# A change to a kernel

A Trainium2 kernel in Tile. Each change is traced through the code before it is run; then its result is given, and at the end why.

## The reference

~~~python
import jax, jax.numpy as jnp
from jax import lax
import numpy as np
D_MODEL = 1024
BATCH = 1
SEQ = 2048
DEPTH = 1
CHUNK = 64
Q_BLOCK = 128
NORM_EPS = 1e-6
MASK_VALUE = -1e30
TINY = 1e-30
MIX_WIDTH = D_MODEL
HGRN_HEADS = 4
HGRN_WIDTH = MIX_WIDTH // 4
HGRN_KEY_DIM = HGRN_WIDTH // HGRN_HEADS
HGRN_VAL_DIM = HGRN_WIDTH // HGRN_HEADS
POOL_WINDOWS = (2, 4, 8, 16)
POOL_GROUPS = len(POOL_WINDOWS)
POOL_WIDTH = MIX_WIDTH // 4
POOL_GROUP_DIM = POOL_WIDTH // POOL_GROUPS
FOX_HEADS = 8
FOX_WIDTH = MIX_WIDTH // 2
FOX_HEAD_DIM = FOX_WIDTH // FOX_HEADS
IN_WIDTHS = (HGRN_WIDTH, HGRN_WIDTH, HGRN_WIDTH, HGRN_WIDTH,
             POOL_WIDTH, POOL_WIDTH,
             FOX_WIDTH, FOX_WIDTH, FOX_WIDTH, FOX_WIDTH, FOX_HEADS)
IN_WIDTH = int(sum(IN_WIDTHS))
IN_SPLIT_POINTS = tuple(int(v) for v in np.cumsum(IN_WIDTHS)[:-1])
kernel_name = "hybrid_hgrn2_pool_fox_stream_encoder"
def _rmsnorm(x, g):
    xf = x.astype(jnp.float32)
    y = xf * lax.rsqrt(jnp.mean(xf * xf, axis=-1, keepdims=True) + NORM_EPS)
    return (y * g.astype(jnp.float32)).astype(x.dtype)
def _hgrn2_chunkwise(q, k, v, log_f):
    B, T, H, dk = q.shape
    dv = v.shape[-1]
    n = T // CHUNK
    def to_chunks(a):
        return a.astype(jnp.float32).reshape(B, n, CHUNK, H, a.shape[-1]).transpose(1, 0, 3, 2, 4)
    qc, kc, vc, gc = to_chunks(q), to_chunks(k), to_chunks(v), to_chunks(log_f)
    pos = jnp.arange(CHUNK)
    causal = (pos[:, None] >= pos[None, :])[:, :, None]
    causal_f = causal.astype(jnp.float32)
    def step(S, inp):
        qi, ki, vi, gi = inp
        b = jnp.cumsum(gi, axis=2)
        diff = b[:, :, :, None, :] - b[:, :, None, :, :]
        decay = jnp.exp(jnp.where(causal, diff, 0.0)) * causal_f
        attn = jnp.einsum('bhtd,bhsd,bhtsd->bhts', qi, ki, decay)
        o = (jnp.einsum('bhts,bhsv->bhtv', attn, vi)
             + jnp.einsum('bhtd,bhdv->bhtv', qi * jnp.exp(b), S))
        b_last = b[:, :, -1, :]
        S = (jnp.exp(b_last)[..., None] * S
             + jnp.einsum('bhsd,bhsv->bhdv', ki * jnp.exp(b_last[:, :, None, :] - b), vi))
        return S, o
    S0 = jnp.zeros((B, H, dk, dv), jnp.float32)
    _, o = lax.scan(step, S0, (qc, kc, vc, gc))
    return o.transpose(1, 0, 3, 2, 4).reshape(B, T, H, dv)
def _multiscale_pool(u):
    B, T, _ = u.shape
    uf = u.astype(jnp.float32).reshape(B, T, POOL_GROUPS, POOL_GROUP_DIM)
    cs = jnp.pad(jnp.cumsum(uf, axis=1), ((0, 0), (1, 0), (0, 0), (0, 0)))
    t = jnp.arange(T, dtype=jnp.float32)
    outs = []
    for g, w in enumerate(POOL_WINDOWS):
        c = cs[:, :, g]
        upper = c[:, 1:]
        lower = jnp.pad(c[:, :T + 1 - w], ((0, 0), (w - 1, 0), (0, 0)))
        count = jnp.minimum(t + 1.0, float(w))[None, :, None]
        outs.append((upper - lower) / count - uf[:, :, g])
    return jnp.stack(outs, axis=2)
def _forgetting_attention(q, k, v, log_f):
    B, T, H, D = q.shape
    c = jnp.cumsum(log_f, axis=1).transpose(0, 2, 1)
    scale = D ** -0.5
    outs = []
    for i in range(T // Q_BLOCK):
        q0, q1 = i * Q_BLOCK, (i + 1) * Q_BLOCK
        s = jnp.einsum('bqhd,bkhd->bhqk', q[:, q0:q1], k[:, :q1]).astype(jnp.float32) * scale
        mask = (q0 + jnp.arange(Q_BLOCK))[:, None] >= jnp.arange(q1)[None, :]
        bias = jnp.where(mask, c[:, :, q0:q1, None] - c[:, :, None, :q1], 0.0)
        p = jax.nn.softmax(jnp.where(mask, s + bias, MASK_VALUE), axis=-1)
        outs.append(jnp.einsum('bhqk,bkhd->bqhd', p.astype(v.dtype), v[:, :q1]))
    return jnp.concatenate(outs, axis=1)
def setup_inputs(seed: int = 0) -> dict:
    key = jax.random.key(seed)
    ks = jax.random.split(key, 11)
    f32 = jnp.float32
    x = jax.random.normal(ks[0], (BATCH, SEQ, D_MODEL), f32)
    lower_bounds = jax.random.normal(ks[1], (DEPTH, HGRN_WIDTH), f32)
    pre_norm_g = 1.0 + 0.05 * jax.random.normal(ks[2], (DEPTH, D_MODEL), f32)
    w_in = jax.random.normal(ks[3], (DEPTH, D_MODEL, IN_WIDTH), f32) * D_MODEL ** -0.5
    hgrn_norm_g = 1.0 + 0.05 * jax.random.normal(ks[4], (DEPTH, HGRN_WIDTH), f32)
    fox_f_bias = jax.random.uniform(ks[5], (DEPTH, FOX_HEADS), f32, minval=1.0, maxval=4.0)
    pool_w = jax.random.normal(ks[6], (DEPTH, POOL_GROUPS, POOL_GROUP_DIM, POOL_GROUP_DIM), f32) * POOL_GROUP_DIM ** -0.5
    pool_scale = jax.random.uniform(ks[7], (DEPTH, POOL_WIDTH), f32, minval=0.5, maxval=1.5)
    w_out = jax.random.normal(ks[8], (DEPTH, MIX_WIDTH, D_MODEL), f32) * MIX_WIDTH ** -0.5
    post_norm_g = 1.0 + 0.05 * jax.random.normal(ks[9], (DEPTH, D_MODEL), f32)
    return {"x": x, "lower_bounds": lower_bounds, "pre_norm_g": pre_norm_g, "w_in": w_in,
            "hgrn_norm_g": hgrn_norm_g, "fox_f_bias": fox_f_bias, "pool_w": pool_w,
            "pool_scale": pool_scale, "w_out": w_out, "post_norm_g": post_norm_g}
def reference(x, lower_bounds, pre_norm_g, w_in, hgrn_norm_g, fox_f_bias, pool_w, pool_scale, w_out, post_norm_g):
    B, T, _ = x.shape
    p = jax.nn.softmax(lower_bounds.astype(jnp.float32), axis=0)
    lbs = jnp.cumsum(p, axis=0) - p[0]
    for l in range(DEPTH):
        h = _rmsnorm(x, pre_norm_g[l])
        proj = jnp.einsum('btd,de->bte', h, w_in[l])
        q_a, f_a, i_a, g_a, u_b, g_b, q_c, k_c, v_c, g_c, f_c = jnp.split(proj, IN_SPLIT_POINTS, axis=-1)
        lb = lbs[l]
        z = f_a.astype(jnp.float32)
        f_gate = lb + (1.0 - lb) * jax.nn.sigmoid(z)
        log_f_a = jnp.log(jnp.maximum(f_gate, TINY))
        k_a = (1.0 - lb) * jax.nn.sigmoid(-z)
        hshape = (B, T, HGRN_HEADS, HGRN_KEY_DIM)
        o_a = _hgrn2_chunkwise(jax.nn.silu(q_a).reshape(hshape), k_a.reshape(hshape),
                               i_a.reshape(B, T, HGRN_HEADS, HGRN_VAL_DIM), log_f_a.reshape(hshape))
        o_a = _rmsnorm(o_a, hgrn_norm_g[l].reshape(HGRN_HEADS, HGRN_VAL_DIM)).reshape(B, T, HGRN_WIDTH)
        o_a = o_a.astype(x.dtype) * jax.nn.silu(g_a)
        pooled = _multiscale_pool(u_b)
        o_b = jnp.einsum('btgc,gcd->btgd', pooled, pool_w[l].astype(jnp.float32)).reshape(B, T, POOL_WIDTH)
        o_b = (o_b * pool_scale[l].astype(jnp.float32)).astype(x.dtype) * jax.nn.silu(g_b)
        log_f_c = jax.nn.log_sigmoid((f_c + fox_f_bias[l]).astype(jnp.float32))
        fshape = (B, T, FOX_HEADS, FOX_HEAD_DIM)
        o_c = _forgetting_attention(q_c.reshape(fshape), k_c.reshape(fshape), v_c.reshape(fshape), log_f_c)
        o_c = o_c.reshape(B, T, FOX_WIDTH).astype(x.dtype) * jax.nn.silu(g_c)
        mixed = jnp.concatenate([o_a, o_b, o_c], axis=-1)
        y = jnp.einsum('bte,ed->btd', mixed, w_out[l])
        x = x + _rmsnorm(y, post_norm_g[l])
    return x
_drawn_inputs = setup_inputs
def setup_inputs(seed=0):
    import zlib
    import numpy as np
    out = dict(_drawn_inputs(seed))
    spreads = {}
    factors = {}
    for name, (base, spread) in spreads.items():
        noise = np.random.default_rng([zlib.crc32(name.encode()), seed]).standard_normal(out[name].shape)
        drawn = base * np.exp(spread * noise) if base else spread * noise
        out[name] = __import__('jax').numpy.asarray(drawn.astype(out[name].dtype))
    for name, factor in factors.items():
        out[name] = (out[name] * factor).astype(out[name].dtype)
    return out
~~~

## The kernel

This version passes the check below. Parts that the changes do not touch are left out, as marked.

~~~python
import math
from contextlib import ExitStack
import concourse.bass as bass
import concourse.tile as tile
from concourse import mybir
from concourse.bass import ds, ts
from concourse.masks import make_identity
from concourse._compat import with_exitstack
F16 = mybir.dt.float16
BF16 = mybir.dt.bfloat16
F32 = mybir.dt.float32
I32 = mybir.dt.int32
I8 = mybir.dt.int8
AF = mybir.ActivationFunctionType
ALU = mybir.AluOpType
AX = mybir.AxisListType
PSUM = bass.MemoryType.PSUM
T = 2048
D = 1024
P = 128
NT = T // P
KC = D // P
GT = 512
NG = T // GT
EPS = 1e-6
TINY = 1e-30
SW = 256.0
SH = 16.0
INV = 1.0 / (SW * SH)
SM = 16.0
SV = 16.0
LEVELS = (64, 32, 16, 8, 4, 2)
WK = 2
NQ = 4
LEAD = 6
LAG = 3
GCPRE = 8
RATE = 0.67
POOL_LV = (64, 32, 16, 8, 4, 2)
LOGP = math.log(256.0)
NEG = -1e30
QA, FA, IA, GA, UB, GB, QC, KCOL, VC, GC, FC = (
    0, 256, 512, 768, 1024, 1280, 1536, 2048, 2560, 3072, 3584)
@with_exitstack
def kernel_body(
    ctx: ExitStack,
    tc: tile.TileContext,
    x, lower_bounds, pre_norm_g, w_in, hgrn_norm_g, fox_f_bias,
    pool_w, pool_scale, w_out, post_norm_g,
    out,
):
    nc = tc.nc
    V, S, G, PE = nc.vector, nc.scalar, nc.gpsimd, nc.tensor
    xf = x[0]
    outf = out[0]
    win = w_in[0]
    wout = w_out[0]
    cp = ctx.enter_context(tc.tile_pool(name="cp", bufs=1))
    spool = ctx.enter_context(tc.tile_pool(name="spool", bufs=3))
    S.preload_act_table_set("natural_log_exp_and_others")
    idf = cp.tile([P, P], F32, tag="idf", name="idf")
    make_identity(nc, idf)
    cneg = cp.tile([P, 8], F32, tag="cneg", name="cneg")
    G.memset(cneg, -0.5)
    g256 = cp.tile([P, KC], F32, tag="g256", name="g256")
    nc.scalar.dma_start(g256, pre_norm_g.rearrange("o (k p) -> p (o k)", p=P), allow_slow_non_contiguous=True)
    V.tensor_scalar(g256, g256, SW, None, op0=ALU.mult)
    fcs = cp.tile([P, NT, 8], F32, tag="fcs", name="fcs")
    chi = cp.tile([P, P], F16, tag="chi", name="chi")
    clo = cp.tile([P, P], F16, tag="clo", name="clo")
    biasg = cp.tile([P, NG, P], F32, tag="biasg", name="biasg")
    cref8 = cp.tile([P, NG, 8], F32, tag="cref8", name="cref8")
    qh_d = tc.dram_tile([4, P, T], F16, name="qh_d")
    ql_d = tc.dram_tile([4, P, T], F16, name="ql_d")
    kh_d = tc.dram_tile([4, P, T], F16, name="kh_d")
    kl_d = tc.dram_tile([4, P, T], F16, name="kl_d")
    na_d = tc.dram_tile([T, 256], F32, name="na_d")
    gc_d = tc.dram_tile([T, 512], F32, name="gc_d")
# ... lines 79 to 85 left out
    hpool = phA.enter_context(tc.tile_pool(name="hpool", bufs=1, reuse_waits="tile"))
    wpool = phA.enter_context(tc.tile_pool(name="wpool", bufs=3, reuse_waits="tile"))
    phP = ExitStack()
    psA = phP.enter_context(tc.tile_pool(name="psA", bufs=1, space=PSUM, reuse_waits="tile"))
    hTh = hpool.tile([P, KC, T], F16, tag="hTh", name="hTh")
    hTl = hpool.tile([P, KC, T], F16, tag="hTl", name="hTl")
    def pj(name):
        return psA.tile([P, 512], F32, tag="pj", name=name, bufs=2)
    def pm(name):
        return psA.tile([P, 512], F32, tag="pm", name=name, bufs=6)
    def load_w(segs, name, pool=None, hi_eng=None):
        n = sum(w for _, w in segs)
        pool = pool or wpool
        wh = pool.tile([P, KC, n], F16, tag="wh", name=f"wh_{name}")
        wl = pool.tile([P, KC, n], F16, tag="wl", name=f"wl_{name}")
        for q in range(KC // WK):
            st = wpool.tile([P, WK, n], F32, tag="wst", name=f"wst_{name}_{q}", bufs=3)
# ... lines 103 to 107 left out
            for kk in range(WK):
                k = q * WK + kk
                if hi_eng is None:
                    S.activation(wh[:, k, :], st[:, kk, :], AF.Copy, bias=0.0, scale=g256[:, k:k + 1])
                else:
                    hi_eng.tensor_scalar(wh[:, k, :], st[:, kk, :], g256[:, k:k + 1], 1.0, op0=ALU.mult, op1=ALU.mult)
                V.scalar_tensor_tensor(wl[:, k, :], st[:, kk, :], g256[:, k:k + 1], wh[:, k, :],
                                       op0=ALU.mult, op1=ALU.subtract)
        return wh, wl
    def proj_cm(ps, w, c0, g):
        wh, wl = w
        tok = ds(g * GT, GT)
        i = 0
        for a, b in ((wh, hTh), (wl, hTh), (wh, hTl)):
            for k in range(KC):
                PE.matmul(ps, a[:, k, c0:c0 + P], b[:, k, tok], start=i == 0, stop=i == 3 * KC - 1)
                i += 1
    def proj_tm(ps, w, c0, n, t):
        wh, wl = w
        tok = ds(t * P, P)
        i = 0
        for k in range(KC):
            for a, b in ((hTh, wh), (hTh, wl), (hTl, wh)):
                PE.matmul(ps, a[:, k, tok], b[:, k, c0:c0 + n], start=i == 0, stop=i == 3 * KC - 1)
                i += 1
    def x_load(xpool, t, tag="xt"):
        xt = (xpool if tag == "xt" else ap).tile([P, D], F32, tag=tag, name=f"xt{t}", bufs=1 if tag == "xt" else 2)
        nc.sync.dma_start(xt, xf[t * P:(t + 1) * P, :])
        ss = xpool.tile([P, 4], F32, tag="ss", name=f"ss{t}", bufs=2)
        xh = xpool.tile([P, D], F16, tag="xh", name=f"xh{t}", bufs=2)
        xl = xpool.tile([P, D], F16, tag="xl", name=f"xl{t}", bufs=2)
        S.activation(xh.bitcast(BF16), xt, AF.Square, bias=0.0, scale=1.0, accum_out=ss[:, 0:1])
        V.tensor_scalar(ss[:, 1:2], ss[:, 0:1], 1.0 / (D * SH * SH), EPS / (SH * SH),
                        op0=ALU.mult, op1=ALU.add)
        G.tensor_tensor(ss[:, 2:3], ss[:, 1:2], cneg[:, 0:1], op=ALU.pow)
        S.activation(xh, xt, AF.Copy, bias=0.0, scale=ss[:, 2:3])
        V.scalar_tensor_tensor(xl, xt, ss[:, 2:3], xh, op0=ALU.mult, op1=ALU.subtract)
        tok = ds(t * P, P)
# ... lines 146 to 148 left out
    ap = xs.enter_context(tc.tile_pool(name="apool", bufs=2, side="right", reuse_waits="tile"))
    def tok_i(t, wi, va):
        tt = t % 4
        pi = pj(f"pi{t}")
        proj_tm(pi[:, :264], wi, 0, 264, t)
        S.activation(va[:, tt, :], pi[:, :256], AF.Copy, bias=0.0, scale=INV)
        S.activation(fcs[:, t, :], pi[:, 256:264], AF.Copy, bias=0.0, scale=INV)
    def t512(tag, nm, bufs=2):
        return ap.tile([P, GT], F32, tag=tag, name=nm, bufs=bufs)
    def tmp(nm):
        return t512("tmp", nm, 4)
    def hgrn_f(g, ct, wf):
# ... lines 161 to 164 left out
        S.activation(E, pf, AF.Abs, bias=0.0, scale=INV)
        S.activation(z, pf, AF.Copy, bias=0.0, scale=INV)
        S.activation(E, E, AF.Exp, bias=0.0, scale=-1.0)
        S.activation(E, E, AF.Ln, bias=1.0, scale=1.0)
# ... lines 169 to 171 left out
        S.activation(z, z, AF.Exp, bias=0.0, scale=1.0)
        k = t512("k", f"k{u}")
        G.tensor_scalar(k, z, lbt[:, 4 + ct:5 + ct], 1.0, op0=ALU.mult, op1=ALU.mult)
        V.tensor_scalar(E, sg, -43.0, None, op0=ALU.max)
        S.activation(E, E, AF.Exp, bias=0.0, scale=-1.0)
        S.activation(E, E, AF.Ln, bias=lbt[:, 4 + ct:5 + ct], scale=lbt[:, 2 + ct:3 + ct])
        V.tensor_tensor(E, E, sg, op=ALU.add)
        V.tensor_scalar(E, E, lbt[:, 6 + ct:7 + ct], None, op0=ALU.max)
        b = t512("b", f"b{u}")
        V.tensor_tensor_scan(b, d0, E, initial=0.0, op0=ALU.mult, op1=ALU.add)
# ... lines 182 to 186 left out
        S.activation(k_d, lfo, AF.Exp, bias=0.0, scale=-1.0)
        S.activation(q_d, lfo, AF.Exp, bias=0.0, scale=1.0)
# ... lines 189 to 192 left out
        S.activation(kk, kk, AF.Exp, bias=0.0, scale=1.0)
        G.tensor_tensor(kk, kk, k, op=ALU.mult)
        e = t512("qhat", f"qhat{u}")
        S.activation(e, b, AF.Exp, bias=0.0, scale=1.0)
        el = ap.tile([P, 4], F32, tag="el", name=f"el{u}", bufs=2)
        V.tensor_copy(el, e.rearrange("p (n t) -> p n t", t=P)[:, :, P - 1])
        return dict(k=k, b=b, qd=q_d, kd=k_d, kk=kk, qh=e, el=el)
    def hgrn_q(g, ct, wq, f):
# ... lines 201 to 205 left out
        S.activation(th, th, AF.Exp, bias=0.0, scale=-1.0)
        V.tensor_scalar(th, th, 1.0, None, op0=ALU.add)
        V.reciprocal(th, th)
        qs = t512("qs", f"qs{u}")
# ... lines 210 to 213 left out
    def hgrn_unit(g, ct, feats, va):
# ... lines 215 to 217 left out
        at = ap.tile([P, 2, 4, P], F32, tag="at", name=f"at{u}", bufs=2)
        for hh in range(2):
            r = ds(64 * hh, 64)
            pd = pm(f"pd{u}_{hh}")
            for tt in range(4):
                tok = ds(tt * P, P)
                PE.matmul(pd[:, tok], f["kd"][r, tok], f["qd"][r, tok], start=tt == 0, stop=tt == 3, skip_group_check=True)
            V.tensor_tensor(at[:, hh], pd.rearrange("p (t s) -> p t s", t=4),
                            mdiag.unsqueeze(1).to_broadcast([P, 4, P]), op=ALU.mult)
        pk = pm(f"pk{u}")
        for tt in range(4):
            PE.transpose(pk[:, tt * P:(tt + 1) * P], f["kk"][:, tt * P:(tt + 1) * P], idf)
        khT = t512("khT", f"khT{u}", 1)
        S.activation(khT, pk, AF.Copy, bias=0.0, scale=1.0)
        yield "B"
        for li, h in enumerate(LEVELS):
            X = t512("X", f"X{u}_{h}", 4)
            Z = Zs[zc[0] % NZ]
# ... lines 236 to 239 left out
            mid = bv[:, :, 0, h - 1:h].to_broadcast([P, n, h])
            E1 = G if h in POOL_LV else V
            E1.tensor_tensor(Xv[:, :, 1, :], bv[:, :, 1, :], mid, op=ALU.subtract)
            E1.tensor_tensor(Xv[:, :, 0, :], mid, bv[:, :, 0, :], op=ALU.subtract)
# ... lines 244 to 253 left out
            for tt in range(4):
                PE.matmul(plv[:, tt].rearrange("p u c -> p (u c)"), X[:, tt * P:(tt + 1) * P], Z[:, tt].rearrange("p u c -> p (u c)"),
                          start=tt == 0, stop=tt == 3, skip_group_check=True)
            nb = 64 // h
            for hh in range(2):
# ... lines 259 to 261 left out
            if li == 1:
                pu = pm(f"pu{u}")
                for tt in range(4):
                    PE.matmul(pu[:, tt * P:(tt + 1) * P], khT[:, tt * P:(tt + 1) * P], va[:, tt, ct * P:(ct + 1) * P],
                              start=tt == 0, stop=tt == 3, skip_group_check=True)
                olds = []
                for tt in range(4):
# ... lines 269 to 276 left out
            if li == 3:
                po = pm(f"po{u}")
                for tt in range(4):
                    PE.matmul(po[:, tt * P:(tt + 1) * P], f["qh"][:, tt * P:(tt + 1) * P], olds[tt], start=tt == 0, stop=False,
                              skip_group_check=True)
            if li % 2 == 1:
                yield "L"
        for tt in range(4):
            for hh in range(2):
                c = 64 * hh
                PE.matmul(po[:, tt * P + c:tt * P + c + 64], at[:, hh, tt, :], va[:, tt, ct * P + c:ct * P + c + 64],
                          start=False, stop=(tt == 3 and hh == 1), skip_group_check=True)
        sq = tmp(f"sq{u}")
        S.activation(sq, po, AF.Square, bias=0.0, scale=1.0)
        rs = ap.tile([P, 16], F32, tag="rs", name=f"rs{u}", bufs=2)
# ... lines 292 to 297 left out
        nc.sync.dma_start(na_d[g * GT:(g + 1) * GT, ct * P:(ct + 1) * P].rearrange("(t p) c -> p t c", p=P),
                          ma.rearrange("p (t c) -> p t c", t=4))
        yield "D"
    def split(pool, src, scale, nm, n=GT):
        hi = pool.tile([P, GT], F16, tag="sph", name=f"{nm}h")[:, :n]
        lo = pool.tile([P, GT], F16, tag="spl", name=f"{nm}l")[:, :n]
        S.activation(hi, src, AF.Copy, bias=0.0, scale=scale)
        if scale == 1.0:
            V.tensor_tensor(lo, src, hi, op=ALU.subtract)
        else:
            V.scalar_tensor_tensor(lo, src, scale, hi, op0=ALU.mult, op1=ALU.subtract)
        return hi, lo
    def store_cm(src, ct, g):
        for v, dst in zip(split(spool, src, 1.0, f"mb{ct}_{g}_"), (bh_d, bl_d)):
            nc.sync.dma_start(dst[4 * g:4 * g + 4, :, ct, :].rearrange("t p c -> p t c"),
                              v.rearrange("p (t c) -> p t c", t=4))
    def store_tm(src, slot, g):
        for v, dst in zip(split(spool, src, 1.0, f"mx{slot}_{g}_"), (mh_d, ml_d)):
            nc.sync.dma_start(dst[g * GT:(g + 1) * GT, slot * P:(slot + 1) * P].rearrange("(t p) c -> p t c", p=P),
                              v.rearrange("p (t c) -> p t c", t=4))
    def kq_chunk(nm, half, c, g, w, hd, ld):
        ps = pj(f"p{nm}{half}{c}{g}")
        proj_cm(ps, w, c * P, g)
        hi, lo = split(spool, ps, INV, f"{nm}{half}{c}{g}")
        ct = 2 * half + c
        nc.sync.dma_start(hd[ct, :, g * GT:(g + 1) * GT], hi)
        nc.sync.dma_start(ld[ct, :, g * GT:(g + 1) * GT], lo)
    def kq_blocks():
        todo = [("k", KCOL, 1, kh_d, kl_d), ("q", QC, 0, qh_d, ql_d), ("q", QC, 1, qh_d, ql_d)]
        ws = [load_w([(todo[0][1] + 256, 256)], "k1")]
        yield
        for n, (nm, base, half, hd, ld) in enumerate(todo):
            if n + 1 < len(todo):
                nx = todo[n + 1]
                ws.append(load_w([(nx[1] + 256 * nx[2], 256)], f"{nx[0]}{nx[2]}"))
            else:
                ws.append(load_w([(GA, 256)], "ga"))
            for c in range(2):
                for g in range(NG):
                    kq_chunk(nm, half, c, g, ws[n], hd, ld)
                    yield
        state["wga"] = ws[-1]
    xstk = ExitStack()
    gwp = xstk.enter_context(tc.tile_pool(name="gwp", bufs=1, side="right", reuse_waits="tile"))
    xpool = xstk.enter_context(tc.tile_pool(name="xpool", bufs=2, side="right", reuse_waits="tile"))
    units = [(g, ct) for g in range(NG) for ct in range(2)]
    def new_tokens(g):
        return ap.tile([P, 4, 256], F32, tag="va", name=f"va{g}", bufs=2)
# ... lines 346 to 356 left out
    lbt = ap.tile([P, 8], F32, tag="lbt", name="lbt", bufs=1)
    nc.sync.dma_start(lbt[:, 0:2], lower_bounds.rearrange("o (c p) -> p (o c)", p=P), allow_slow_non_contiguous=True)
    lb_e = ap.tile([P, 2], F32, tag="lb_e", name="lb_e", bufs=1)
    V.tensor_tensor(lb_e, lbt[:, 0:2], lbt[:, 0:2], op=ALU.subtract)
    S.activation(lb_e, lb_e, AF.Exp, bias=0.0, scale=1.0)
    lb_r = ap.tile([P, 2], F32, tag="lb_r", name="lb_r", bufs=1)
# ... lines 363 to 365 left out
    V.tensor_scalar(lbt[:, 4:6], lbt[:, 2:4], -1.0, 1.0, op0=ALU.mult, op1=ALU.add)
    V.tensor_scalar(lb_e, lbt[:, 2:4], 2.0 ** -50, None, op0=ALU.max)
    V.tensor_scalar(lb_r, lbt[:, 2:4], TINY, 2.0 ** -50, op0=ALU.max, op1=ALU.min)
    S.activation(lb_e, lb_e, AF.Ln, bias=0.0, scale=1.0)
    S.activation(lb_r, lb_r, AF.Ln, bias=0.0, scale=2.0 ** 50)
    V.tensor_tensor(lbt[:, 6:8], lb_e, lb_r, op=ALU.add)
    d0 = ap.tile([P, GT], F32, tag="d0", name="d0", bufs=1)
    G.memset(d0, 1.0)
    G.memset(d0.rearrange("p (n t) -> p n t", t=P)[:, :, 0:1], 0.0)
    odd = ap.tile([P, 2], F32, tag="odd", name="odd", bufs=1)
# ... lines 376 to 378 left out
    for h in LEVELS:
        m = ap.tile([P, 64], I8, tag=f"m{h}", name=f"m{h}", bufs=1)
# ... lines 381 to 387 left out
    mdiag = ap.tile([P, P], F32, tag="mdiag", name="mdiag", bufs=1)
# ... lines 389 to 395 left out
    idh = cp.tile([P, P], F16, tag="idh", name="idh")
    V.tensor_copy(idh, idf)
    idb = cp.tile([P, P], BF16, tag="idb", name="idb")
    V.tensor_copy(idb, idf)
    negq = cp.tile([P, P], BF16, tag="negq", name="negq")
# ... lines 401 to 403 left out
    negk = cp.tile([P, P], BF16, tag="negk", name="negk")
# ... lines 405 to 407 left out
    NS = 5
    Sst, Scur = [], [0, 0]
    for ct in range(2):
        Sst.append([])
        for i in range(NS):
            s0 = ap.tile([P, P], F32, tag=f"S{ct}_{i}", name=f"S{ct}_{i}", bufs=1)
            V.memset(s0, 0.0)
            Sst[ct].append(s0)
    NZ = 3
    Zs = []
    for i in range(NZ):
        z = ap.tile([P, 4, 2, 64], F32, tag=f"Z{i}", name=f"Z{i}", bufs=1)
# ... lines 420 to 427 left out
    x_load(xpool, 7)
    prev = None
    kq = None
    for n, (g, ct) in enumerate(units):
        nxt = units[n + 1] if n + 1 < len(units) else None
        def fill(j):
            if ct == 0 and g + 1 < NG:
# ... lines 435 to 440 left out
            elif ct == 1:
                if j % 2 == 0:
                    kq_chunk("k", 0, j // 2, g, wk0, kh_d, kl_d)
                elif g + 2 < NG:
                    x_load(xpool, 4 * (g + 2) + 2 + j // 2)
            else:
                next(kq)
        gen = hgrn_unit(g, ct, feats, toks[g])
        if n == 5:
            kq = kq_blocks()
            next(kq)
        if nxt:
            feats[nxt] = hgrn_f(nxt[0], nxt[1], wf)
        else:
            next(kq)
        if prev:
            next(prev)
        if nxt:
            hgrn_q(nxt[0], nxt[1], wq, feats[nxt])
        else:
            next(kq)
        next(gen)
        fill(0)
        fill(1)
        next(gen)
        fill(2)
        next(gen)
        fill(3)
        next(gen)
        prev = gen
    next(kq)
    next(kq)
    next(prev)
    xstk.close()
    xs.close()
    vp = ctx.enter_context(tc.tile_pool(name="vp", bufs=1, side="right", reuse_waits="tile"))
    Vt = vp.tile([P, NT, 8, 130], F16, tag="Vt", name="Vt")
    G.memset(Vt[:, :, :, 64:65], SV)
    K2, KA = [None] * NG, [None] * NG
    for c in range(2):
        K2[c] = vp.tile([P, 8, GT], F16, tag=f"K2_{c}", name=f"K2_{c}")
        KA[c] = vp.tile([P, 8, GT], F16, tag=f"KA_{c}", name=f"KA_{c}")
    QMs, QQs, QBs = [], [], []
    for i in range(NQ):
        qm = vp.tile([P, GT], F16, tag=f"QM{i}", name=f"QM{i}")
        G.memset(qm[64:68], 256.0)
        G.memset(qm[64:66], 0.0)
        qb = vp.tile([P, GT], F16, tag=f"QB{i}", name=f"QB{i}")
        G.memset(qb[64:68], 0.0)
        QMs.append(qm)
        QBs.append(qb)
        QQs.append(vp.tile([P, GT], F16, tag=f"QQ{i}", name=f"QQ{i}"))
    bs = ExitStack()
    fp = bs.enter_context(tc.tile_pool(name="fpool", bufs=1, side="right", reuse_waits="tile"))
    def fgates():
        fb = fp.tile([P, 8], F32, tag="fb", name="fb")
        nc.sync.dma_start(fb, fox_f_bias[0:1, :].to_broadcast([P, 8]))
        iot = fp.tile([P, P], I32, tag="iot", name="iot")
        G.iota(iot, pattern=[[1, P]], base=P, channel_multiplier=-1)
        V.tensor_scalar(iot, iot, 7, None, op0=ALU.bitwise_and)
        dlt = fp.tile([P, P], F32, tag="dlt", name="dlt")
        V.tensor_scalar(dlt, iot, 0, None, op0=ALU.is_equal)
        A0 = fp.tile([P, P], F32, tag="A0", name="A0")
        G.affine_select(out=A0, in_=dlt, pattern=[[1, P]], compare_op=ALU.is_ge, fill=0.0, base=-8, channel_multiplier=-1)
        V.tensor_tensor(fcs, fcs, fb.unsqueeze(1).to_broadcast([P, NT, 8]), op=ALU.add)
        fz = fcs.rearrange("p n h -> p (n h)")
        ea = fp.tile([P, P], F32, tag="ea", name="ea")
        S.activation(ea, fz, AF.Abs, bias=0.0, scale=1.0)
        S.activation(ea, ea, AF.Exp, bias=0.0, scale=-1.0)
        S.activation(ea, ea, AF.Ln, bias=1.0, scale=1.0)
        V.scalar_tensor_tensor(ea, fz, 0.0, ea, op0=ALU.min, op1=ALU.subtract)
        Bs, Ls = [], []
        for g in range(NG):
            Bg = fp.tile([P, P], F32, tag=f"B{g}", name=f"B{g}")
            G.affine_select(out=Bg, in_=dlt, pattern=[[0, P]], compare_op=ALU.is_ge, fill=0.0,
                            base=32 * g - 1, channel_multiplier=-1)
            Lg = fp.tile([P, P], F32, tag=f"L{g}", name=f"L{g}")
# ... lines 518 to 520 left out
        ones = fp.tile([P, P], F32, tag="ones", name="ones")
        G.memset(ones, 1.0)
        yield
        p1 = pm("fT")
        PE.transpose(p1[:, :P], ea, idf)
        lfT = fp.tile([P, P], F32, tag="lfT", name="lfT")
        V.tensor_copy(lfT, p1[:, :P])
        cw = fp.tile([P, P], F32, tag="cw", name="cw")
        V.tensor_tensor_scan(cw, ones, lfT, initial=0.0, op0=ALU.mult, op1=ALU.add)
        totb = fp.tile([P, P], F32, tag="totb", name="totb")
        V.tensor_scalar(totb, ones, cw[:, P - 1:P], None, op0=ALU.mult)
        yield
        pdl = pm("dl")
        pcr = pm("cr")
        for g in range(NG):
            PE.matmul(pdl[:, g:g + 1], Ls[g], totb[:, 0:1], start=g == 0, stop=g == NG - 1, skip_group_check=True)
            PE.matmul(pcr[:, 8 * g:8 * g + 8], totb, Bs[g][:, 0:8], start=g == 0, stop=g == NG - 1, skip_group_check=True)
        dl = fp.tile([P, NG], F32, tag="dl", name="dl")
        V.tensor_copy(dl, pdl[:, :NG])
        V.tensor_scalar(cref8.rearrange("p g h -> p (g h)"), pcr[:, :32], 8.0, None, op0=ALU.mult)
        crs = []
        for g in range(NG):
            cr = fp.tile([P, P], F32, tag=f"crel{g}", name=f"crel{g}")
            V.tensor_scalar(cr, cw, dl[:, g:g + 1], None, op0=ALU.add)
            crs.append(cr)
        c32 = fp.tile([P, P], F32, tag="c32", name="c32")
        V.tensor_scalar(c32, crs[0], -1.0 / 32, None, op0=ALU.mult)
        V.tensor_copy(chi, c32)
        V.tensor_tensor(clo, c32, chi, op=ALU.subtract)
        for i, src in enumerate((chi, clo)):
            nc.sync.dma_start(c_d[i].rearrange("h (t c) -> t h c", c=P), src)
        yield
        pb = pm("pbias")
        for g in range(NG):
            PE.transpose(pb[:, g * P:(g + 1) * P], crs[g], idf)
        V.tensor_scalar(biasg.rearrange("p g c -> p (g c)"), pb, -1.0, LOGP, op0=ALU.mult, op1=ALU.add)
        yield
    fg = fgates()
    i = 0
    for _ in kq:
        if i % 3 == 0:
            next(fg, None)
        i += 1
    for _ in fg:
        pass
    bs.close()
    bp = bs.enter_context(tc.tile_pool(name="bpool", bufs=2, side="right", reuse_waits="tile"))
    pscl = bp.tile([P, 2], F32, tag="pscl", name="pscl", bufs=1)
    nc.sync.dma_start(pscl, pool_scale.rearrange("o (c p) -> p (o c)", p=P), allow_slow_non_contiguous=True)
    V.tensor_scalar(pscl, pscl, SM * INV * 0.5, None, op0=ALU.mult)
    def kload(c):
        G.memset(KA[c][64:68], 256.0)
        tok = ds(c * GT, GT)
        nc.sync.dma_start(KA[c][66:68], c_d[:, :, tok])
        nc.sync.dma_start(KA[c][0:64], kh_d[:, :, tok].rearrange("c (e p) t -> p (c e) t", p=64))
        nc.sync.dma_start(K2[c][0:64], kh_d[:, :, tok].rearrange("c (e p) t -> p (c e) t", p=64))
        nc.sync.dma_start(K2[c][64:128], kl_d[:, :, tok].rearrange("c (e p) t -> p (c e) t", p=64))
    def v_block(half):
        w = load_w([(VC + 256 * half, 256)], f"v{half}") if half else wv0
        for t in range(NT):
            ps = pj(f"pv{half}_{t}")
            proj_tm(ps[:, :256], w, 0, 256, t)
            pv = ps[:, :256].rearrange("p (h d) -> p h d", d=64)
            vh = Vt[:, t, 4 * half:4 * half + 4, 0:64]
            S.activation(vh, pv, AF.Copy, bias=0.0, scale=INV * SV)
            V.scalar_tensor_tensor(Vt[:, t, 4 * half:4 * half + 4, 65:129], pv, INV * SV, vh, op0=ALU.mult, op1=ALU.subtract)
            yield
    def pool_block(wu, wgb):
        later = None
        for ct in range(2):
            pw = bp.tile([P, P], F32, tag="pw", name=f"pw{ct}", bufs=2)
            V.memset(pw, 0.0)
            for q in range(2):
                nc.sync.dma_start(pw[64 * q:64 * q + 64, 64 * q:64 * q + 64], pool_w[0, 2 * ct + q])
            wins = (2, 4) if ct == 0 else (8, 16)
            cor = bp.tile([P, 16], F32, tag="cor", name=f"cor{ct}", bufs=2)
            G.iota(cor, pattern=[[1, 16]], base=1, channel_multiplier=0, allow_small_or_imprecise_dtypes=True)
            invw = bp.tile([P, 1], F32, tag="invw", name=f"invw{ct}", bufs=2)
            for q in range(2):
# ... lines 600 to 602 left out
            V.reciprocal(cor, cor)
            carry = None
            for g in range(NG):
                pu = pj(f"pu{ct}{g}")
                proj_cm(pu, wu, ct * P, g)
                ut = bp.tile([P, 16 + GT], F32, tag="ut", name=f"ut{ct}{g}", bufs=2)
                if g == 0:
                    V.memset(ut[:, 0:16], 0.0)
                else:
                    V.tensor_copy(ut[:, 0:16], carry[:, GT:GT + 16])
                S.activation(ut[:, 16:], pu, AF.Copy, bias=0.0, scale=INV)
                carry = ut
                cur, n = ut, 16 + GT
                accs = {}
                wd = 1
                while wd < wins[1]:
                    nx = bp.tile([P, 16 + GT], F32, tag=f"acc{wd.bit_length() % 2}", name=f"acc{ct}{g}_{wd}", bufs=1)
# ... lines 620 to 624 left out
                po = bp.tile([P, GT], F32, tag="po", name=f"po{ct}{g}", bufs=2)
# ... lines 626 to 633 left out
                gt = bp.tile([P, GT], F32, tag="gtb", name=f"gtb{ct}{g}", bufs=2)
# ... lines 635 to 638 left out
                def later(ct=ct, g=g, po=po, gt=gt, pw=pw):
                    pp = pm(f"pp{ct}{g}")
                    PE.matmul(pp, pw, po, start=True, stop=True)
                    mb = bp.tile([P, GT], F32, tag="mb", name=f"mb{ct}{g}", bufs=1)
                    V.scalar_tensor_tensor(mb, pp, pscl[:, ct:ct + 1], gt, op0=ALU.mult, op1=ALU.mult)
                    store_cm(mb, ct, g)
                yield
        yield
        later()
    wv0 = load_w([(VC, 256)], "v0")
    gnb = bp.tile([P, 256], F32, tag="gnb", name="gnb", bufs=1)
    nc.sync.dma_start(gnb, hgrn_norm_g[0:1, :].to_broadcast([P, 256]))
    V.tensor_scalar(gnb, gnb, SM * INV * 0.5, None, op0=ALU.mult)
    for t in range(NT):
        rows = slice(t * P, (t + 1) * P)
        na = bp.tile([P, 256], F32, tag="na", name=f"na{t}", bufs=2)
# ... lines 655 to 657 left out
        ga = bp.tile([P, 256], F32, tag="ga", name=f"ga{t}", bufs=1)
# ... lines 659 to 665 left out
        for _ in v_block(half):
# ... lines 667 to 671 left out
    for _ in pool_block(wu, wgb):
# ... lines 673 to 676 left out
    wk = ctx.enter_context(tc.tile_pool(name="wk", bufs=2, side="right", reuse_waits="tile"))
    psB = ctx.enter_context(tc.tile_pool(name="psB", bufs=1, space=PSUM, reuse_waits="tile"))
    def bank(tag, name, bufs=2):
        return psB.tile([P, 512], F32, tag=tag, name=name, bufs=bufs)
    def gc_steps():
        for t in range(NT):
            for half in range(2):
                ps = bank("ty", f"pgc{half}_{t}")
                proj_tm(ps[:, :256], wgc[half], 0, 256, t)
                gt = spool.tile([P, 256], F32, tag="gtc", name=f"gtc{half}_{t}", bufs=2)
                S.activation(gt, ps[:, :256], AF.Tanh, bias=0.0, scale=INV * 0.5)
                V.scalar_tensor_tensor(gt, gt, 1.0, ps[:, :256], op0=ALU.add, op1=ALU.mult)
                nc.sync.dma_start(gc_d[t * P:(t + 1) * P, 256 * half:256 * half + 256], gt)
                yield
    lz = {}
    def open_late():
        phA.close()
        kp = ctx.enter_context(tc.tile_pool(name="kp", bufs=1, reuse_waits="tile"))
        for c in range(2, NG):
            K2[c] = kp.tile([P, 8, GT], F16, tag=f"K2_{c}", name=f"K2_{c}")
            KA[c] = kp.tile([P, 8, GT], F16, tag=f"KA_{c}", name=f"KA_{c}")
        lz["kp"] = kp
        lz["woh"] = kp.tile([P, KC, D], F16, tag="woh", name="woh")
        lz["wol"] = kp.tile([P, KC, D], F16, tag="wol", name="wol")
        lz["gpo"] = kp.tile([P, D], F32, tag="gpo", name="gpo")
    def late_loads():
        kp, woh, wol = lz["kp"], lz["woh"], lz["wol"]
        kload(2)
        for k in range(KC):
            st = kp.tile([P, D], F32, tag="xr", name=f"wo{k}", bufs=2)
            kr = (0, 1, 4, 5, 6, 7, 2, 3)[k]
            nc.sync.dma_start(st, wout[kr * P:(kr + 1) * P, :])
            S.activation(woh[:, k, :], st, AF.Copy, bias=0.0, scale=SW)
            V.scalar_tensor_tensor(wol[:, k, :], st, SW, woh[:, k, :], op0=ALU.mult, op1=ALU.subtract)
            yield
        nc.sync.dma_start(lz["gpo"], post_norm_g[0:1, :].to_broadcast([P, D]))
        kload(3)
        yield
    order = [(g, h) for g in range(NG) for h in range(8)]
    def max_steps():
        for n, (g, h) in enumerate(order):
            i = n % NQ
            r = slice(64 * (h % 2), 64 * (h % 2) + 64)
            tok = ds(g * GT, GT)
            nc.sync.dma_start(QMs[i][0:64], qh_d[h // 2, r, tok])
            nc.sync.dma_start(QQs[i][0:64], qh_d[h // 2, r, tok])
            nc.sync.dma_start(QQs[i][64:128], qh_d[h // 2, r, tok])
            nc.sync.dma_start(QBs[i][0:64], ql_d[h // 2, r, tok])
            M = wk.tile([P, 4, 4], F32, tag="M", name=f"M{g}_{h}", bufs=2) if g else None
            Mf = wk.tile([P, 4], F32, tag="Mf", name=f"Mf{g}_{h}", bufs=2)
            for qi in range(4):
                for c in range(g + 1):
                    last = c == g
                    w = (qi + 1) * P if last else GT
                    mx = bank("mx", f"mx{g}_{h}_{qi}_{c}")
                    PE.matmul(mx[:, :w], QMs[i][:68, qi * P:(qi + 1) * P], KA[c][:68, h, :w], start=True, stop=not last)
                    if last:
                        PE.matmul(mx[:, w - P:w], idb, negq, start=False, stop=True)
                    dst = M[:, qi, c:c + 1] if g else Mf[:, qi:qi + 1]
                    V.tensor_reduce(dst, mx[:, :w], op=ALU.max, axis=AX.X)
                    yield n
            if g > 0:
                V.tensor_reduce(Mf, M[:, :, :g + 1], op=ALU.max, axis=AX.X)
            V.tensor_scalar(Mf, Mf, cref8[:, g, h:h + 1], -1.0 / 256, op0=ALU.add, op1=ALU.mult)
            Mc = wk.tile([P, 4, 2], F16, tag="Mc", name=f"Mc{g}_{h}", bufs=2)
            V.tensor_copy(Mc[:, :, 0], Mf)
            V.tensor_tensor(Mc[:, :, 1], Mf, Mc[:, :, 0], op=ALU.subtract)
            yield n
            pt = bank("ty", f"mt{g}_{h}")
            for qi in range(4):
                PE.matmul(pt[64:66, qi * P:(qi + 1) * P], Mc[:, qi, :], idh, start=qi == 0, stop=qi == 3, skip_group_check=True)
            S.activation(QBs[i][64:66], pt[64:66], AF.Copy, bias=0.0, scale=1.0)
            yield n + 1
    def scores(n, g, h, j):
        i = n % NQ
        q0 = max(0, j - 4 * g)
        off = q0 * P
        diag = j >= 4 * g
        c, jj = j // 4, j % 4
        st = bank("st", f"st{g}_{h}_{j}")
        PE.matmul(st[:, off:], K2[c][:, h, jj * P:(jj + 1) * P], QQs[i][:, off:], start=True, stop=False)
        PE.matmul(st[:, off:], KA[c][:68, h, jj * P:(jj + 1) * P], QBs[i][:68, off:], start=False, stop=not diag)
        if diag:
            PE.matmul(st[:, off:off + P], idb, negk, start=False, stop=True)
        pf = wk.tile([P, GT], F32, tag="pf", name=f"pf{g}_{h}_{j}", bufs=3)
        ph = wk.tile([P, GT], F16, tag="ph", name=f"ph{g}_{h}_{j}", bufs=5)
        pl = wk.tile([P, GT], F16, tag="pl", name=f"pl{g}_{h}_{j}", bufs=4)
        bias = biasg[:, g, 8 * j + h:8 * j + h + 1]
        k = state["step"] % 4
        state["step"] += 1
        S.activation(pf[:, off:], st[:, off:], AF.Exp, bias=bias, scale=0.125)
        if k % 2 == 0:
            G.tensor_scalar(ph[:, off:], pf[:, off:], 1.0, 1.0, op0=ALU.mult, op1=ALU.mult)
        else:
            S.activation(ph[:, off:], st[:, off:], AF.Exp, bias=bias, scale=0.125)
        (G if k == 1 else V).tensor_tensor(pl[:, off:], pf[:, off:], ph[:, off:], op=ALU.subtract)
        return ph, pl, q0
    def values(n, g, h, j, ph, pl, q0):
        if j == 0:
            state[n] = bank("o", f"o{g}_{h}")
        po = state[n]
        pov = po[:, :260].rearrange("p (q d) -> p q d", d=65)
        for qi in range(q0, 4):
            qs = slice(qi * P, (qi + 1) * P)
            PE.matmul(pov[:, qi, :], ph[:, qs], Vt[:, j, h, 0:65], start=(j == 0 and qi == 0), stop=False, skip_group_check=True)
            PE.matmul(pov[:, qi, 0:64], ph[:, qs], Vt[:, j, h, 65:129], start=False, stop=False, skip_group_check=True)
            PE.matmul(pov[:, qi, :], pl[:, qs], Vt[:, j, h, 0:65], start=False, stop=(j == 4 * g + qi), skip_group_check=True)
        if j < 4 * g + 3:
            return
        if h % 2 == 0:
            state["oc"] = wk.tile([P, 4, P], F32, tag="oc", name=f"oc{g}_{h}", bufs=2)
            state["gt"] = wk.tile([P, 4, P], F32, tag="gt", name=f"gtl{g}_{h}", bufs=1)
            nc.sync.dma_start(state["gt"], gc_d[g * GT:(g + 1) * GT, (h // 2) * P:(h // 2 + 1) * P].rearrange("(q p) c -> p q c", p=P))
        oc, gt = state["oc"], state["gt"]
        rl = wk.tile([P, 4], F32, tag="rl", name=f"rl{g}_{h}", bufs=2)
        V.reciprocal(rl, pov[:, :, 64])
        V.tensor_scalar(rl, rl, SM * INV * 0.5, None, op0=ALU.mult)
        cs = slice(64 * (h % 2), 64 * (h % 2) + 64)
        V.tensor_tensor(oc[:, :, cs], pov[:, :, 0:64], rl.unsqueeze(2).to_broadcast([P, 4, 64]), op=ALU.mult)
# ... lines 796 to 799 left out
    def out_tile(t, tags):
        kp, woh, wol, gpo = lz["kp"], lz["woh"], lz["wol"], lz["gpo"]
        mh = kp.tile([P, KC, P], F16, tag="mh", name=f"mh{t}", bufs=2)
        ml = kp.tile([P, KC, P], F16, tag="ml", name=f"ml{t}", bufs=2)
# ... lines 804 to 806 left out
        ss = kp.tile([P, 4], F32, tag="oss", name=f"oss{t}", bufs=2)
        xr = kp.tile([P, D], F32, tag="xr", name=f"xr{t}", bufs=2)
        nc.sync.dma_start(xr, xf[t * P:(t + 1) * P, :])
        yt = kp.tile([P, D], F32, tag="yt", name=f"yt{t}", bufs=2)
        yield
        for q in range(2):
            py = bank(tags[q], f"y{t}_{q}")
            i = 0
            cs = slice(512 * q, 512 * q + 512)
            for k in range(KC):
                for a, b in ((mh, woh), (mh, wol), (ml, woh)):
                    PE.matmul(py, a[:, k, :], b[:, k, cs], start=i == 0, stop=i == 3 * KC - 1)
                    i += 1
                if k < KC - 1:
                    yield
            junk = kp.tile([P, GT], BF16, tag="junk", name=f"ojunk{t}_{q}", bufs=1)
            S.activation(junk, py, AF.Square, bias=0.0, scale=1.0, accum_out=ss[:, q:q + 1])
            V.tensor_tensor(yt[:, cs], py, gpo[:, cs], op=ALU.mult)
            yield
        V.tensor_tensor(ss[:, 2:3], ss[:, 0:1], ss[:, 1:2], op=ALU.add)
        V.tensor_scalar(ss[:, 2:3], ss[:, 2:3], 1.0 / D, EPS * (SM * SW) ** 2, op0=ALU.mult, op1=ALU.add)
        G.tensor_tensor(ss[:, 3:4], ss[:, 2:3], cneg[:, 0:1], op=ALU.pow)
        V.scalar_tensor_tensor(yt, yt, ss[:, 3:4], xr, op0=ALU.mult, op1=ALU.add)
        nc.sync.dma_start(outf[t * P:(t + 1) * P, :], yt)
    def out_steps():
        for t in range(NT):
            tail = t >= NT - 4
            tags = (("ty", "ty"), ("st", "st"), ("mx", "mx"), ("o", "o"))[t % 4] if tail else ("ty", "ty")
            while t // 4 >= state["done"]:
                yield False
            for _ in out_tile(t, tags):
                yield True
    state["done"] = 0
    maxs = max_steps()
    outs = out_steps()
    loads = iter(())
    gcs = gc_steps()
    pend = []
    durs = [4 * g + 4 for g, h in order]
    starts = [sum(durs[:n]) for n in range(len(order))]
    deadlines = []
    for n in range(len(order)):
        d0_ = durs[max(n - 1, 0)]
        y = durs[n] + 2
        for k in range(y):
            deadlines.append(starts[n] - d0_ - LEAD + (k + 1) * d0_ / y)
    credit = 0.0
    def pop_value():
        a = pend.pop(0)
        values(*a)
        n, g, h, j = a[:4]
        if h == 7 and j == 4 * g + 3:
            state["closing"] = (state["step"] + 10, g)
    for _ in range(GCPRE):
        next(gcs)
    step = 0
    for n, (g, h) in enumerate(order):
        for j in range(4 * g + 4):
            while deadlines and deadlines[0] <= step:
                deadlines.pop(0)
                next(maxs)
            pend.append((n, g, h, j) + scores(n, g, h, j))
            if gcs is not None:
                if next(gcs, 0) == 0:
                    gcs = None
                    open_late()
                    loads = late_loads()
            elif step % 2 == 0:
                next(loads, None)
            if "closing" in state and state["step"] >= state["closing"][0]:
                state["done"] = state.pop("closing")[1] + 1
            credit += RATE
            while credit >= 1.0:
                credit -= 1.0
                if not next(outs, False):
                    credit = 0.0
            if len(pend) > LAG:
                pop_value()
            step += 1
    while pend:
        pop_value()
    state["done"] = NG
    for _ in outs:
        pass
_INS = ['x', 'lower_bounds', 'pre_norm_g', 'w_in', 'hgrn_norm_g', 'fox_f_bias', 'pool_w', 'pool_scale', 'w_out', 'post_norm_g']
_OUTS = [((1, 2048, 1024), 'float32')]
def kernel(**inputs):
    import numpy as _np
    import concourse.bacc as _bacc
    import concourse.tile as _tile
    from concourse import mybir as _mybir
    from concourse.bass_utils import run_bass_kernel_spmd as _run
    nc = _bacc.Bacc("TRN2", target_bir_lowering=False, num_devices=1)
    arrays, args = {}, []
    for name in _INS:
        a = _np.ascontiguousarray(inputs[name])
        arrays[f"in_{name}_dram"] = a
        args.append(nc.dram_tensor(f"in_{name}_dram", a.shape, _mybir.dt.from_np(a.dtype), kind="ExternalInput").ap())
    for i, (shape, dtype) in enumerate(_OUTS):
        dt = _mybir.dt.from_np(_np.dtype(dtype))
        args.append(nc.dram_tensor(f"out_{i}_dram", shape, dt, kind="ExternalOutput").ap())
    with _tile.TileContext(nc) as tc:
        kernel_body(tc, *args)
    r = _run(nc, [arrays], core_ids=[0])
    got = tuple(r.results[0][f"out_{i}_dram"] for i in range(len(_OUTS)))
    return got[0]
~~~

## The check

Each version is built for the chip and then run in the instruction-level simulator with its race detector on. The run must end, and the outputs must be finite and agree with the reference within bounds. A version can fail by a data race, a semaphore race, a deadlock, NaN or inf, wrong values, a read of memory that it has not written, or a refusal by the build. The simulator fills memory that was never written with NaN and refuses most reads of bytes that still belong to an earlier tile. Tile gives a tile its slot at its first write; tiles of one tag take their slots in the order in which the code first writes them, while other ready work may be reordered; a deadlock over slots is found when the kernel is built. The race detector takes semaphore waits and drains, with what follows from them, as order. Queue order serves between TensorE's matmuls and transposes, except in the row-tile case below; on another engine it does not order a compute instruction's write after an earlier compute instruction's read, whatever the distance. It also counts as data races, when nothing orders them, two engines on one PSUM bank and 32-partition quadrant, reads included; two matmuls from different row tiles of one tiling mode into one bank and quadrant; and two Pool instructions in which different Q7 cores both read or both write the same 16 partitions, the cores being counted from each operand's start partition. A wait on an engine's compute instruction covers its earlier compute instructions. Most reads of SBUF or PSUM bytes last written under another tensor's name are refused, padding included.

## Change 1, to the kernel above

~~~diff
--- before.py
+++ after.py
@@ -33,6 +33,7 @@
 WK = 2
 NQ = 4
 LEAD = 6
+MTL = 2
 LAG = 3
 GCPRE = 8
 RATE = 0.67
@@ -724,6 +725,7 @@
             nc.sync.dma_start(QBs[i][0:64], ql_d[h // 2, r, tok])
             M = wk.tile([P, 4, 4], F32, tag="M", name=f"M{g}_{h}", bufs=2) if g else None
             Mf = wk.tile([P, 4], F32, tag="Mf", name=f"Mf{g}_{h}", bufs=2)
+            left = MTL if n else 0
             for qi in range(4):
                 for c in range(g + 1):
                     last = c == g
@@ -734,6 +736,9 @@
                         PE.matmul(mx[:, w - P:w], idb, negq, start=False, stop=True)
                     dst = M[:, qi, c:c + 1] if g else Mf[:, qi:qi + 1]
                     V.tensor_reduce(dst, mx[:, :w], op=ALU.max, axis=AX.X)
+                    left -= 1
+                    if left == 0:
+                        mt()
                     yield n
             if g > 0:
                 V.tensor_reduce(Mf, M[:, :, :g + 1], op=ALU.max, axis=AX.X)
@@ -742,11 +747,15 @@
             V.tensor_copy(Mc[:, :, 0], Mf)
             V.tensor_tensor(Mc[:, :, 1], Mf, Mc[:, :, 0], op=ALU.subtract)
             yield n
-            pt = bank("ty", f"mt{g}_{h}")
-            for qi in range(4):
-                PE.matmul(pt[64:66, qi * P:(qi + 1) * P], Mc[:, qi, :], idh, start=qi == 0, stop=qi == 3, skip_group_check=True)
-            S.activation(QBs[i][64:66], pt[64:66], AF.Copy, bias=0.0, scale=1.0)
-            yield n + 1
+            def mt(g=g, h=h, i=i, Mc=Mc):
+                pt = bank("ty", f"mt{g}_{h}")
+                for qi in range(4):
+                    PE.matmul(pt[64:66, qi * P:(qi + 1) * P], Mc[:, qi, :], idh, start=qi == 0, stop=qi == 3,
+                              skip_group_check=True)
+                S.activation(QBs[i][64:66], pt[64:66], AF.Copy, bias=0.0, scale=1.0)
+        for _ in range(MTL):
+            yield n
+        mt()
     def scores(n, g, h, j):
         i = n % NQ
         q0 = max(0, j - 4 * g)
@@ -847,7 +856,7 @@
     deadlines = []
     for n in range(len(order)):
         d0_ = durs[max(n - 1, 0)]
-        y = durs[n] + 2
+        y = durs[n] + 1 + (MTL if n == len(order) - 1 else 0)
         for k in range(y):
             deadlines.append(starts[n] - d0_ - LEAD + (k + 1) * d0_ / y)
     credit = 0.0
@@ -864,7 +873,7 @@
         for j in range(4 * g + 4):
             while deadlines and deadlines[0] <= step:
                 deadlines.pop(0)
-                next(maxs)
+                next(maxs, None)
             pend.append((n, g, h, j) + scores(n, g, h, j))
             if gcs is not None:
                 if next(gcs, 0) == 0:
~~~

### Trace

1. The diff, hunk by hunk.
 - Hunk 1: adds the constant `MTL = 2`.
 - Hunk 2: `left = MTL if n else 0` at the head of each head's work in `max_steps`.
 - Hunk 3: counts `left` down after each `V.tensor_reduce` and calls `mt()` at 0.
 - Hunk 4: moves the `"ty"` bank, its four matmuls into `pt[64:66]` and the copy to `QBs[i][64:66]` into a closure `mt`. It removes `yield n + 1`, and puts `MTL` yields and one `mt()` after the loop over `order`.
 - Hunk 5: changes the deadline count `y`.
 - Hunk 6: `next(maxs)` becomes `next(maxs, None)`.

2. Does the closure bind the right head? `def mt(g=g, h=h, i=i, Mc=Mc)` freezes its values at definition. For n=0, `left` goes 0 to -1, -2, -3, -4, so the undefined name is never called. For n=1 (g=0, four blocks), `left` goes 2, 1, 0, and the second block calls the closure of n=0. For n=8 (g=1, eight blocks) the second block calls that of n=7. Each head except n=31 therefore gets exactly one call from its successor.

3. Does `Mc` survive the delay? It has `bufs=2`. `Mc` of n=1 is first written after all blocks of n=1, and `mt` of n=0 is emitted at block two. `Mc` of n=2 takes n=0's slot later still, so its writer comes after the reader in code order and Tile orders the reuse. Nothing here fails.

4. Is `QBs[i][64:66]` written before `scores` of the same head is emitted? The call that runs `mt` of n is k=1 of n+1, with deadline `starts[n+1] - durs[n] - 6 + 2*durs[n]/y`. For n=1, starts[2]=8, giving 8-4-6+8/5 = -0.4, which is served at step 0, before starts[1]=4. For n=16 (g=2, durs 12, y 13), it is starts[16]-6+24/13, about 4.2 steps before starts[16]. For n=30 (durs 16; n+1=31 has y=16+1+2=19), it is starts[30]-6+32/19, about 4.3 steps early. All heads 0 to 30 are in time.

5. Can the write hit a QB still in use? QB index n%4 was last read by scores of n-4, emitted by starts[n-3]-1. In group 0 that is starts[n]-13, while `mt` of n comes near starts[n]-4.4. Tile tracks the WAR dependency between PE and ScalarE. This closes.

6. PSUM: is a `"ty"` bank held across the call? `pt` is allocated, written by four matmuls and read by one activation inside one call. `out_tile` holds one `"ty"` bank across its yields in the non-tail case and `gc_steps` finishes its bank within a step, so two slots suffice. The first matmul has `start=True` and the others start False on disjoint columns. By the Trainium skill's PSUM page, clear bits make those overwrite. The output is partitions 64:66 and operands are F16, as before. No bank fault is found.

7. Is the last `mt()` ever reached? Yields per head are `durs[n]` in the blocks plus one after `Mc`. The sum of durs is 8*(4+8+12+16)=320, so the loop gives 320+32=352 yields. After the loop come two more yields, numbers 353 and 354, and only then `mt()`. Reaching it takes call 355.

8. How many calls are made? Deadlines number sum(durs[n]+1)+MTL = 352+2 = 354, and each popped deadline makes one `next(maxs, None)`. Call 354 stops at the second yield of `for _ in range(MTL)`. The last deadline is starts[31]-16-6+16 = starts[31]-6, so all are consumed. No later printed line advances `maxs`: the tail runs only `pop_value()` and `outs`. The default in `next` never comes into play, because the generator never ends. So `mt` of n=31 (g=3, h=7) is never emitted.

9. What does `scores` of n=31 then read? i=31%4=3. `QBs[3][0:64]` holds head 7's q low part by its DMA, but rows 64:66 hold what `mt` of n=27 (g=3, h=3) wrote. Those bytes are initialised and belong to the same tile, so this is no unwritten read, and Tile orders the accesses, so it is no race. There is no wait on a missing producer, so no hang.

10. Does softmax cancel the wrong shift? Mathematically a per-query shift cancels against column 64, so finite arithmetic could hide it. The range decides. Rows 64:66 contribute 256*Mc = -(max + cref8). With the right max, `pf` peaks near exp(LOGP)=256. With head 3's it peaks near 256*exp(m7-m3), where m is max over keys of (q·k/8 - c_k) relative to the reference of the group.

11. How large is m7-m3? -c_k grows along the 512 queries of group 3 by each head's own forgetting rate. `fox_f_bias` is uniform in 1 to 4, and mean -log_sigmoid(bias+N(0,1)) is roughly 0.39 at 1, 0.18 at 2, 0.075 at 3 and 0.03 at 4. Biases of 3 and 4 already give about 23 over 512 tokens; 1 and 3 give about 160. Random drift adds a few units. The offset in `Ls` is partly left out, but `cref8[:, g, h:h+1]` gives each head its own reference for the group.

12. Which way does it fail? If m7-m3 exceeds ln(65504/256), about 5.5, the F16 `ph` becomes inf, `pl = pf - ph` becomes -inf, and their sums in `pov` give NaN. If m7-m3 is below about -23, both `ph` and `pl` round to 0, `pov[:, :, 64]` is 0, `V.reciprocal` gives inf and 0*inf gives NaN. Between these bounds, fp16 subnormals only lose precision. Rows late in the group should leave the band unless heads 3 and 7 have nearly equal biases.

13. Does it reach the output? `oc` of h=7 feeds the mixed rows of tokens 1536 to 2047, and `out_tile` contracts over all channels, so a NaN spoils the whole row of `yt`.

14. Weighing. The missing emission is certain on every schedule: 354 calls against the 355 needed. No race, slot or build fault was found ahead of it. The forecast is inf or NaN from the fp16 probabilities of head 7 in the last group. Merely wrong values are the second choice, and a pass needs nearly equal maxima in heads 3 and 7.

Verdict before the run: it produces NaN or inf (chance of passing: 4 in 100).

### Result

The version produced NaN or inf.

~~~text
NonfiniteError: ph3_7_12_16107 has 29266 nonfinite elements, 44.6563720703125%
~~~

## Trying a fix

Steps 7 and 8 found it: 354 calls, `mt` of n=31 in call 355. `ph3_7_12` is g=3, h=7, j=12 of that head; its 29266 nonfinite elements (44.66% of 128 x 512) follow from `QBs[3][64:66]` keeping head 3's shift. One tail yield fewer is needed.

~~~diff
--- before.py
+++ after.py
@@ -754,5 +754,5 @@
                               skip_group_check=True)
                 S.activation(QBs[i][64:66], pt[64:66], AF.Copy, bias=0.0, scale=1.0)
-        for _ in range(MTL):
+        for _ in range(MTL - 1):
             yield n
         mt()
~~~

With one tail yield there are 353 stops, so call 354, the last deadline at `starts[31] - 6`, runs `mt` of n=31 before its first `scores`. `Mc` and `QBs[3]` stay ordered by Tile, and the call opens one `"ty"` bank beside at most one held by `out_tile`, as for earlier heads. The remaining risk is a fault in the tail of the kernel that the first failure hid; none is visible. Chance of passing: 93 in 100.

The patched version passed the check.

The pass confirms that the missing call was the fault; it says nothing of which rows had overflowed, and the patched version was not run on a chip. The patch cures the fault. Call 354 now runs the last `mt()` and ends the generator, with its deadline at step 298, before step 304. The last head waits two calls after `Mc`, as the others do, so nothing of the change is given up. No other printed place needs mending.

## Why change 1 failed

The deciding rule comes from the code: work placed after a generator's last yield needs one call more than there are yields. Before the change, `mt` stood ahead of its head's own last yield, so any call that reached that yield had emitted it. The instructions were simply absent, so a chip would compute from the same stale rows (not run there).

The trace in hindsight. Steps 7 and 8 decided it; steps 9 and 12 gave the stale rows and the F16 overflow. Steps 11 and 12 rested on estimated forgetting rates and on `Ls`, whose lines are partly left out. The result settles the doubt left there: the maxima of heads 3 and 7 differ enough for overflow, since an underflow would have left `ph` at a finite 0. It does not show the underflow branch or the NaN in `pov`. For the patched version the same count gives 353 yields for 354 deadlines.

To carry over. When work is moved behind a generator's last yield, count the `next` calls against the yields plus one, and check that the driver makes that last call before the consumer is emitted. A missing call raises nothing, with or without a default in `next`; the default hides only the generator's end, on the call that runs off it and on any later one.
